# A change to a kernel

A Trainium2 kernel in Tile. Each change is traced through the code before it is run; then its result is given, and at the end why.

## The inputs

From the reference program:

~~~python
D_MODEL = 1024
BATCH = 1
SEQ = 2048
DEPTH = 1
CHUNK = 64
D_SSM = D_MODEL // 2
SSM_GROUP = 16
N_SSM_GROUPS = D_SSM // SSM_GROUP
SSM_STATE = 64
D_RWKV = D_MODEL // 2
RWKV_HEAD = 64
N_RWKV_HEADS = D_RWKV // RWKV_HEAD
DECAY_LORA = 64
AAA_LORA = 64
GATE_LORA = 128
D_RWKV_IN = 3 * D_RWKV + GATE_LORA + DECAY_LORA + AAA_LORA
D_IN = D_SSM + D_RWKV_IN + 2 * D_MODEL
D_FF = 4 * D_MODEL
RMS_EPS = 1e-6
GN_EPS = 64e-5
L2_EPS = 1e-12
MIN_NEG_REAL = -1e-4
kernel_name = "hybrid_s5_rwkv7_gated_block"
_first_inputs = setup_inputs
_narrow_inputs = setup_inputs
~~~

The reference program's inputs, by name, type and shape:

~~~text
x: float32 [1, 2048, 1024]
norm1_g: float32 [1, 1024]
w_in: float32 [1, 1024, 4352]
lam_re: float32 [1, 32, 64]
lam_im: float32 [1, 32, 64]
log_dt: float32 [1, 32]
b_re: float32 [1, 32, 64, 16]
b_im: float32 [1, 32, 64, 16]
c_re: float32 [1, 32, 16, 64]
c_im: float32 [1, 32, 16, 64]
d_skip: float32 [1, 512]
w_glu: float32 [1, 512, 512]
b_glu: float32 [1, 512]
mu_rwkv: float32 [1, 1792]
w0: float32 [1, 512]
w2: float32 [1, 64, 512]
a0: float32 [1, 512]
a2: float32 [1, 64, 512]
g2: float32 [1, 128, 512]
k_k: float32 [1, 512]
k_a: float32 [1, 512]
r_k: float32 [1, 8, 64]
lnx_g: float32 [1, 512]
lnx_b: float32 [1, 512]
w_branch: float32 [1, 1024, 1024]
w_out: float32 [1, 1024, 1024]
norm2_g: float32 [1, 1024]
w_ff1: float32 [1, 1024, 4096]
w_ff2: float32 [1, 4096, 1024]
norm_f_g: float32 [1024]
~~~

## The kernel

This version passes the check below. Parts that the changes do not touch are left out, as marked.

~~~python
import math
from contextlib import ExitStack
import numpy as np
import concourse.bass as bass
import concourse.tile as tile
from concourse import mybir
from concourse._compat import with_exitstack
F32 = mybir.dt.float32
F32R = mybir.dt.float32r
U32 = mybir.dt.uint32
I32 = mybir.dt.int32
ACTF = mybir.ActivationFunctionType
ALU = mybir.AluOpType
PSUM = bass.MemoryType.PSUM
DRAM = bass.MemoryType.DRAM
S = 2048
DM = 1024
NK = DM // 128
WT = 512
NW = S // WT
KAPPA = math.exp(-0.5)
VEC = ["norm1_g", "mu_rwkv", "norm2_g", "b_glu", "w0", "a0", "k_k", "k_a", "r_k", "lnx_g", "lnx_b"]
VEC_N = {"norm1_g": 8, "mu_rwkv": 14, "norm2_g": 8}
VOFF = {}
# ... lines 25 to 28 left out
NVEC = _o
CST = [("ident", 128), ("r7", 16), ("bo", 128), ("bo64", 128), ("cent", 128), ("msi", 128),
       ("lvl", 320), ("i64", 64), ("rst", 512)]
COFF = {}
# ... lines 33 to 36 left out
NCST = _o
NCST_A = 144
def shape_constants():
    c = np.zeros((128, NCST), np.float32)
    def put(n, a):
        o, w = COFF[n]
        c[:, o:o + w] = a
# ... lines 44 to 58 left out
    put("rst", np.tile((np.arange(128) % 64 != 0).astype(np.float32), 4)[None, :])
    return np.concatenate([c, lv[0].astype(np.float32)], 1)
NCST_T = NCST + 64
def weave(main, *others, ratio=1):
    others = [g for g in others if g is not None]
    for _ in main:
        for _ in range(ratio):
            for g in list(others):
                if next(g, StopIteration) is StopIteration:
                    others.remove(g)
    for g in others:
        for _ in g:
            pass
def robin(*gens):
    gens = [g for g in gens if g is not None]
    live = [g for g in gens if not getattr(g, "side", False)]
    while live:
        for g in list(gens):
            if next(g, StopIteration) is StopIteration:
                gens.remove(g)
                if g in live:
                    live.remove(g)
class Side:
    side = True
    def __init__(self, g):
        self.g = g
    def __next__(self):
        return next(self.g)
    def __iter__(self):
        return self
class Late:
    def __init__(self, n=1):
        self.q, self.n = [], n
    def put(self, f):
        self.q.append(f)
        while len(self.q) > self.n:
            self.q.pop(0)()
    def flush(self):
        while self.q:
            self.q.pop(0)()
def mm3(nc, ps, wh, wl, xh, xl, start, stop):
    nc.tensor.matmul(ps, wh, xl, start=start, stop=False)
    nc.tensor.matmul(ps, wl, xh, start=False, stop=False)
    nc.tensor.matmul(ps, wh, xh, start=False, stop=stop)
class Net:
    pass
def split_const(x, n):
    parts = []
    for i in range(n):
        if i < n - 1:
            m, e = math.frexp(x)
            p = math.ldexp(round(m * 512), e - 9)
        else:
            p = x
        parts.append(p)
        x -= p
    return parts
def rms_scale(nc, pool, K, xt, name, sq):
    ss = pool.tile([128, 1], F32, tag="ss", name=f"ss{name}")
    nc.scalar.activation(sq, xt, ACTF.Square, accum_out=ss)
    rs = pool.tile([128, 1], F32, tag="rs", name=f"rs{name}")
    nc.gpsimd.tensor_scalar(rs, ss, 1.0 / DM, 1e-6, op0=ALU.mult, op1=ALU.add)
    rq = pool.tile([128, 1], F32, tag="rq", name=f"rq{name}")
    nc.gpsimd.tensor_tensor(rq, rs, K.mhalf, op=ALU.pow)
    return rq
def s5_stream(tc, nc, K, io, u_d, z_d, pool, ps):
    NP = 2
    st = pool.tile([128, 32], F32, name="lam")
    nc.sync.dma_start(st, io["lam"])
    ldt = pool.tile([128, 16], F32, name="ldt")
    for e in range(2):
        nc.sync.dma_start(ldt[64 * e:64 * e + 64, :], io["ldt"][e:e + 1, :].partition_broadcast(64))
    bc = pool.tile([128, 4, 16, 16], F32, name="bc")
    nc.sync.dma_start(bc, io["bc"])
    dsk = pool.tile([128, 512], F32, name="dsk")
    nc.sync.dma_start(dsk, io["dsk"].partition_broadcast(128))
    yield
    def t16(n):
        return pool.tile([128, 16], F32, name=n)
    V = nc.vector
# ... lines 139 to 141 left out
    MAGIC = 12582912.0
    en, er, ep, ex = t16("en"), t16("er"), t16("ep"), t16("ex")
    ei = [pool.tile([128, 16], I32, name=f"ei{i}") for i in range(2)]
# ... lines 145 to 148 left out
        V.tensor_scalar(en, en, MAGIC, None, op0=ALU.add)
        V.tensor_scalar(en, en, MAGIC, None, op0=ALU.subtract)
# ... lines 151 to 156 left out
        V.tensor_scalar(ep, ep, 1.0, None, op0=ALU.add)
        V.tensor_scalar(ex, en, -126.0, 127.0, op0=ALU.max, op1=ALU.min)
        V.tensor_tensor(en, en, ex, op=ALU.subtract)
# ... lines 160 to 167 left out
    V.tensor_tensor(al, lr, dt, op=ALU.mult)
    V.tensor_tensor(th, li, dt, op=ALU.mult)
# ... lines 170 to 172 left out
    V.tensor_scalar(kq, kq, MAGIC, None, op0=ALU.add)
    V.tensor_scalar(kq, kq, MAGIC, None, op0=ALU.subtract)
    cur = th
    for part in split_const(2.0 * math.pi, 4):
        V.scalar_tensor_tensor(r0, kq, -part, cur, op0=ALU.mult, op1=ALU.add)
        cur = r0
# ... lines 179 to 185 left out
    PW = pool.tile([128, 2, 9, 16], F32, name="PW")
    PR = pool.tile([128, 2, 9, 16], F32, name="PR")
    A8 = pool.tile([128, 2, 16, 16], F32, name="A8")
    NI = pool.tile([128, 2, 16, 16], F32, name="NI")
# ... lines 190 to 194 left out
    def cmul(orr, oi, ar, ai, br, bi):
        V.tensor_tensor(c1, ai, bi, op=ALU.mult)
        V.tensor_tensor(c2, ai, br, op=ALU.mult)
        V.tensor_tensor(orr, ar, br, op=ALU.mult)
        V.tensor_tensor(oi, ar, bi, op=ALU.mult)
        V.tensor_tensor(orr, orr, c1, op=ALU.subtract)
        V.tensor_tensor(oi, oi, c2, op=ALU.add)
# ... lines 202 to 213 left out
    V.tensor_tensor(den, lr, lr, op=ALU.mult)
    V.tensor_tensor(c1, li, li, op=ALU.mult)
    V.tensor_tensor(den, den, c1, op=ALU.add)
    V.reciprocal(den, den)
    V.tensor_scalar(xm1, PW[:, 0, 1, :], 1.0, None, op0=ALU.subtract)
    V.tensor_tensor(c1, xm1, lr, op=ALU.mult)
    V.tensor_tensor(c2, PW[:, 1, 1, :], li, op=ALU.mult)
    V.tensor_tensor(c1, c1, c2, op=ALU.add)
    V.tensor_tensor(qr, c1, den, op=ALU.mult)
    V.tensor_tensor(c1, PW[:, 1, 1, :], lr, op=ALU.mult)
    V.tensor_tensor(c2, xm1, li, op=ALU.mult)
    V.tensor_tensor(c1, c1, c2, op=ALU.subtract)
    V.tensor_tensor(qi, c1, den, op=ALU.mult)
    bb = pool.tile([128, 2, 16, 16], F32, name="bb")
    t256 = pool.tile([128, 16, 16], F32, tag="tg", name="t256")
# ... lines 229 to 236 left out
    CB = pool.tile([128, 2, NP, 2, 16], F32, name="CB")
    FB = pool.tile([128, 2, NP, 2, 8, 16], F32, name="FB")
    X = pool.tile([128, 2, NP, 257], F32, name="X")
    TZ = pool.tile([128, 8, 2 * NP, 16], F32, name="TZ")
# ... lines 241 to 245 left out
    def s5ps(n):
        return ps.tile([128, 512], F32, tag="s5", name=n)
    def prev_x(c0):
        return X[:, :, :, c0:c0 + 128]
    for q in range(16 // NP):
# ... lines 251 to 253 left out
        ut = pool.tile([128, 2, 8, fw], F32, tag="ut", name=f"ut{q}")
        for hf in range(2):
            nc.sync.dma_start(ut[:, hf], u_d.rearrange("(h c t) f -> h c t f", h=2, t=8)[hf, :, :, f0:f0 + fw])
        G = pool.tile([128, 2, NP, 8, 16], F32, tag="G", name=f"G{q}")
        tg = pool.tile([128, NP, 8, 16], F32, tag="tg", name=f"tg{q}")
        shp = [128, NP, 8, 16]
        def pw(a, i, lo):
            return a[:, i, lo:lo + 8, p0:p0 + NP].rearrange("p t g -> p g t").unsqueeze(3).to_broadcast(shp)
        def mb(a, i):
            return a[:, i, p0:p0 + NP, :].unsqueeze(2).to_broadcast(shp)
        V.tensor_tensor(G[:, 0], pw(PR, 0, 1), mb(bb, 0), op=ALU.mult)
        V.tensor_tensor(tg, pw(PR, 1, 1), mb(bb, 1), op=ALU.mult)
        V.tensor_tensor(G[:, 0], G[:, 0], tg, op=ALU.subtract)
        V.tensor_tensor(G[:, 1], pw(PR, 0, 1), mb(bb, 1), op=ALU.mult)
        V.tensor_tensor(tg, pw(PR, 1, 1), mb(bb, 0), op=ALU.mult)
# ... lines 269 to 273 left out
        F0 = pool.tile([128, 2, NP, 8, 16], F32, tag="F0", name=f"F0{q}")
        V.tensor_tensor(F0[:, 0], pw(PW, 0, 1), mb(bc, 2), op=ALU.mult)
        V.tensor_tensor(tg, pw(PW, 1, 1), mb(bc, 3), op=ALU.mult)
        V.tensor_tensor(F0[:, 0], F0[:, 0], tg, op=ALU.subtract)
        V.tensor_tensor(F0[:, 1], pw(PW, 1, 1), mb(bc, 2), op=ALU.mult)
        V.tensor_tensor(tg, pw(PW, 0, 1), mb(bc, 3), op=ALU.mult)
# ... lines 280 to 292 left out
        E = pool.tile([128, 2, NP, 128], F32, tag="E", name=f"E{q}")
# ... lines 294 to 299 left out
        KK = pool.tile([128, 2 * NP, 16], F32, tag="KK", name=f"KK{q}")
# ... lines 301 to 306 left out
        ug = pool.tile([128, 2, 2 * NP, 8, 16], F32, tag="ug", name=f"ug{q}")
# ... lines 308 to 310 left out
        uT = pool.tile([128, 2 * NP, 256], F32, tag="uT", name=f"uT{q}")
# ... lines 312 to 320 left out
        for g in range(NP):
            px = s5ps(f"px{q}_{g}")
            for ri in range(2):
                for e in range(2):
                    nc.tensor.matmul(px[64 * e:64 * e + 64, ri * 256:ri * 256 + 256],
                                     E[:, ri, g, 64 * e:64 * e + 64], uT[:, 2 * g + e, :], start=True, stop=True)
            nc.scalar.copy(X[:, :, g, 1:257], px.rearrange("p (r c) -> p r c", r=2))
        yield
        XB = X[:, :, :, 1:257].rearrange("p r g (b i) -> p r g b i", i=16)
        m1 = pool.tile([128, 2, NP, 16], F32, tag="m1", name=f"m1{q}")
        m2 = pool.tile([128, 2, NP, 16], F32, tag="m2", name=f"m2{q}")
        def cof(a, ri, k, n):
            return a[:, ri, k, p0:p0 + NP].unsqueeze(2).to_broadcast([128, NP, n])
        def caxpy(dst, src, k, n, d1, d2):
            for ri in range(2):
                V.tensor_tensor(d1[:, ri, :, 0:n], src[ri], cof(A8, 0, k, n), op=ALU.mult)
                V.tensor_tensor(d2[:, ri, :, 0:n], src[1 - ri], cof(NI, ri, k, n), op=ALU.mult)
            V.tensor_tensor(d1[:, :, :, 0:n], d1[:, :, :, 0:n], d2[:, :, :, 0:n], op=ALU.add)
            V.tensor_tensor(dst, dst, d1[:, :, :, 0:n], op=ALU.add)
# ... lines 340 to 347 left out
        f1 = pool.tile([128, 15, 15], F32, tag="f1", name=f"f1{q}")
        f2 = pool.tile([128, 15, 15], F32, tag="f2", name=f"f2{q}")
        for g in range(NP):
            for ri in range(2):
                def pwb(a, r):
                    return a[:, r, 0:15, p0 + g].unsqueeze(1).to_broadcast([128, 15, 15])
                def car(r):
                    return XB[:, r, g, 0:15, 15:16].to_broadcast([128, 15, 15])
# ... lines 356 to 361 left out
        zt = pool.tile([128, 2, 8, fw], F32, tag="ut", name=f"zt{q}")
        for hf in range(2):
            c0 = 128 * hf
            py = s5ps(f"py{q}_{hf}")
            for g in range(NP):
                o = g * 256
                for e in range(2):
# ... lines 369 to 371 left out
                    for ri in range(2):
                        nc.tensor.matmul(py[:, oe:oe + 128], X[:, ri, g, c0:c0 + 128],
                                         FB[:, ri, g, e].rearrange("p t m -> p (t m)"), start=False, stop=(ri == 1))
            nc.scalar.activation(zt[:, hf].rearrange("p t (g m) -> p g t m", m=16),
                                 py.rearrange("p (g t m) -> p g t m", t=8, m=16), ACTF.Gelu_apprx_tanh)
            nc.sync.dma_start(z_d.rearrange("(h c t) f -> h c t f", h=2, t=8)[hf, :, :, f0:f0 + fw], zt[:, hf])
            yield
def phase_a(tc, nc, K, io, u_d, pm_d, h_d, z_d):
    with ExitStack() as st:
        hpool = st.enter_context(tc.tile_pool(name="a_h", bufs=1))
        psm = st.enter_context(tc.tile_pool(name="a_psm", bufs=4, space=PSUM))
        pss = st.enter_context(tc.tile_pool(name="a_pss", bufs=4, space=PSUM))
        HH = [hpool.tile([128, NK, S // 2], F32R, name=f"hh{i}") for i in range(2)]
        HL = [hpool.tile([128, NK, S // 2], F32R, name=f"hl{i}") for i in range(2)]
        g1 = K.vec("norm1_g")
        with ExitStack() as s2:
            np_ = s2.enter_context(tc.tile_pool(name="a_n", bufs=2))
            wuh = np_.tile([128, 4, NK, 128], F32R, name="wuh", bufs=1)
            wul = np_.tile([128, 4, NK, 128], F32R, name="wul", bufs=1)
            def norm_window(w):
                xn = []
                for i in range(4):
                    t = 4 * w + i
                    xt = np_.tile([128, DM], F32, tag="xt", name=f"xt{t}")
                    nc.sync.dma_start(xt, io["x"][128 * t:128 * t + 128, :])
                    xs = np_.tile([128, DM], F32, tag="xn", name=f"xn{t}", bufs=5)
                    rq = rms_scale(nc, np_, K, xt, f"a{t}", xs)
                    nc.vector.tensor_scalar(xs, xt, rq, None, op0=ALU.mult)
                    xn.append(xs)
                    yield
                o = 512 * (w % 2)
                for k in range(NK):
                    pt = pss.tile([128, 512], F32, tag="s5", name=f"pt{w}_{k}")
                    for i in range(4):
                        nc.tensor.transpose(pt[:, 128 * i:128 * i + 128], xn[i][:, 128 * k:128 * k + 128], K.ident)
                    hh = HH[w // 2][:, k, o:o + 512]
                    hl = HL[w // 2][:, k, o:o + 512]
                    nc.scalar.activation(hh, pt, ACTF.Copy, scale=g1[:, k:k + 1])
                    nc.vector.scalar_tensor_tensor(hl, pt, g1[:, k:k + 1], hh, op0=ALU.mult, op1=ALU.subtract)
                    if k % 2:
                        yield
                spill.append(w)
            spill = []
            def do_spill():
                while spill:
                    w = spill.pop(0)
                    o = 512 * (w % 2)
                    nc.sync.dma_start(h_d[0, w], HH[w // 2][:, :, o:o + 512].bitcast(F32))
                    nc.sync.dma_start(h_d[1, w], HL[w // 2][:, :, o:o + 512].bitcast(F32))
            def u_half(h):
                late = Late()
                for t in range(8):
                    pu = psm.tile([128, 512], F32, tag="mm", name=f"u{h}_{t}")
# ... lines 425 to 433 left out
                    us = np_.tile([128, 512], F32, tag="us", name=f"us{h}_{t}")
                    nc.scalar.copy(us, pu)
                    late.put(lambda t=t, us=us: nc.sync.dma_start(
                        u_d.rearrange("(h c t) f -> h c t f", h=2, t=8)[h, :, t, :], us))
                    yield
                late.flush()
            def wu_load():
                for m in range(4):
                    wr = np_.tile([128, NK, 128], F32, tag="wur", name=f"wur{m}")
                    nc.sync.dma_start(wr, io["win"][m])
                    nc.vector.tensor_copy(wuh[:, m], wr)
                    nc.gpsimd.tensor_tensor(wul[:, m], wr, wuh[:, m], op=ALU.subtract)
                    yield
            weave(norm_window(0))
            weave(norm_window(1), wu_load())
            def rest():
                yield from norm_window(2)
                yield from norm_window(3)
# ... lines 452 to 454 left out
        wp = st.enter_context(tc.tile_pool(name="a_w", bufs=2))
        sp = st.enter_context(tc.tile_pool(name="a_s5", bufs=1))
        mu = K.vec("mu_rwkv")
        om = wp.tile([128, 14], F32, name="om", bufs=1)
        nc.vector.tensor_scalar(om, mu, -1.0, 1.0, op0=ALU.mult, op1=ALU.add)
        def load(m):
            wr = wp.tile([128, NK, 128], F32, tag="wr", name=f"wr{m}")
            nc.sync.dma_start(wr, io["win"][m])
            wh = wp.tile([128, NK, 128], F32R, tag="wh", name=f"wh{m}")
            wl = wp.tile([128, NK, 128], F32R, tag="wl", name=f"wl{m}")
            nc.scalar.copy(wh, wr)
            nc.gpsimd.tensor_tensor(wl, wr, wh, op=ALU.subtract)
            return wh, wl
        def dense():
            nxt = load(4)
            late = Late()
            for m in range(4, 18):
                wh, wl = nxt
                if m + 1 < 18:
                    nxt = load(m + 1)
                last = None
                i = m - 4
                for w in range(NW):
                    pp = psm.tile([128, 512], F32, tag="mm", name=f"p{m}_{w}")
                    o = 512 * (w % 2)
                    for k in range(NK):
                        mm3(nc, pp, wh[:, k], wl[:, k], HH[w // 2][:, k, o:o + 512], HL[w // 2][:, k, o:o + 512],
                            k == 0, k == NK - 1)
                        if k == 3:
                            yield
                    sg = wp.tile([128, 512], F32, tag="sg", name=f"sg{m}_{w}", bufs=3)
                    nc.scalar.activation(sg, pp, ACTF.Copy, scale=om[:, i:i + 1])
                    nc.vector.scalar_tensor_tensor(sg[:, 1:512], pp[:, 0:511], mu[:, i:i + 1], sg[:, 1:512],
                                                   op0=ALU.mult, op1=ALU.add)
                    if w:
                        nc.vector.scalar_tensor_tensor(sg[:, 0:1], last, mu[:, i:i + 1], sg[:, 0:1],
                                                       op0=ALU.mult, op1=ALU.add)
                    if w < NW - 1:
                        last = wp.tile([128, 1], F32, tag="lc", name=f"lc{m}_{w}")
                        nc.vector.tensor_copy(last, pp[:, 511:512])
                    late.put(lambda i=i, w=w, sg=sg: nc.sync.dma_start(
                        pm_d[128 * i:128 * i + 128, 512 * w:512 * w + 512], sg))
                    yield
            late.flush()
        weave(dense(), s5_stream(tc, nc, K, io, u_d, z_d, sp, pss))
def phase_b(tc, nc, K, io, pm_d, ob_d, h_d, gt_d):
    V, A, P, T = nc.vector, nc.scalar, nc.gpsimd, nc.tensor
    NS = S // 128
    with ExitStack() as st:
        cp = st.enter_context(tc.tile_pool(name="b_c", bufs=1))
        ep = st.enter_context(tc.tile_pool(name="b_e", bufs=1))
        xp = st.enter_context(tc.tile_pool(name="b_x", bufs=3))
        ip = st.enter_context(tc.tile_pool(name="b_i", bufs=1))
        gw = st.enter_context(tc.tile_pool(name="b_w", bufs=1))
        psd = st.enter_context(tc.tile_pool(name="b_pd", bufs=2, space=PSUM))
        psg = st.enter_context(tc.tile_pool(name="b_pg", bufs=2, space=PSUM))
        psi = st.enter_context(tc.tile_pool(name="b_pi", bufs=2, space=PSUM))
        psc = st.enter_context(tc.tile_pool(name="b_pc", bufs=1, space=PSUM))
        psy = st.enter_context(tc.tile_pool(name="b_py", bufs=1, space=PSUM))
        ct = cp.tile([128, NCST_T], F32, name="cstb")
        nc.sync.dma_start(ct, io["cst"])
        def cst(n):
            o, w = COFF[n]
            return ct[:, o:o + w]
# ... lines 519 to 525 left out
        lora = cp.tile([128, 512], F32, name="lora")
        nc.sync.dma_start(lora, io["lora"])
        g2 = cp.tile([128, 512], F32, name="g2")
# ... lines 529 to 531 left out
        ika = cp.tile([128, 4], F32, name="ika")
        V.tensor_scalar(ika, k_a, -1.0, 1.0, op0=ALU.mult, op1=ALU.add)
        geps = cp.tile([128, 1], F32, name="geps")
        P.memset(geps, 64e-5)
        cmid = cp.tile([128, 4, 2 * NS + 1], F32, name="cmid")
        eend = cp.tile([128, 4, 2 * NS + 1], F32, name="eend")
        gam = cp.tile([128, 4, 2 * NS + 1], F32, name="gam")
        P.memset(eend, 0.0)
        SB = [cp.tile([128, 4, 128], F32, name=f"SB{i}") for i in range(2)]
        for t in SB:
            P.memset(t, 0.0)
        def gps(n):
            return psg.tile([128, 512], F32, tag="g", name=n)
        D = [dict() for _ in range(NS)]
        def load(s):
            d = D[s]
            for i, n in enumerate(("rm", "km", "vm")):
                d[n] = xp.tile([128, 4, 128], F32, tag=n, name=f"{n}{s}", bufs=3 if n == "vm" else 2)
                nc.sync.dma_start(d[n], pm_d[512 * i:512 * i + 512, 128 * s:128 * s + 128].rearrange(
                    "(h p) t -> p h t", p=128))
            d["xl"] = ep.tile([128, 2, 128], F32, tag="xl", name=f"xl{s}", bufs=2)
            nc.sync.dma_start(d["xl"], pm_d[1536:1792, 128 * s:128 * s + 128].rearrange("(h p) t -> p h t", p=128))
        def fl(a):
            return a.rearrange("p h t -> p (h t)")
        def elem(s):
# ... lines 557 to 562 left out
            def tmp(n):
                return ep.tile([128, 4, 128], F32, tag=n, name=f"{n}{s}")
            A.activation(xl[0:64, 1, :], xl[0:64, 1, :], ACTF.Tanh)
            sg = xp.tile([128, 128], F32, tag="sgx", name=f"sgx{s}", bufs=3)
            A.activation(sg, xl[:, 0, :], ACTF.Sigmoid)
            d["sgx"] = sg
            kr = tmp("kr")
            V.tensor_tensor(kr, km, k_k.unsqueeze(2).to_broadcast([128, 4, 128]), op=ALU.mult)
# ... lines 571 to 575 left out
            sig, aa = tmp("sig"), xp.tile([128, 4, 128], F32, tag="aa", name=f"aa{s}", bufs=2)
# ... lines 577 to 594 left out
            for c in range(2):
                V.tensor_tensor(ev[:, :, c, :], ev[:, :, c, :],
                                cmid[:, :, 2 * s + c:2 * s + c + 1].to_broadcast([128, 4, 64]), op=ALU.subtract)
            P.tensor_copy(eend[:, :, 2 * s + 1:2 * s + 3], ev[:, :, :, 63])
            P.tensor_tensor(sig, e1, sig, op=ALU.subtract)
            ga = gam[:, :, 2 * s:2 * s + 2]
            P.tensor_tensor(ga, eend[:, :, 2 * s:2 * s + 2], cm, op=ALU.add)
# ... lines 602 to 605 left out
            for h in range(4):
                kf = ep.tile([128, 128], F32, tag=f"kf{h}", name=f"kf{s}_{h}")
# ... lines 608 to 612 left out
            AR = xp.tile([128, 4, 2, 128], F32, tag="AR", name=f"AR{s}")
# ... lines 614 to 635 left out
            kt = xp.tile([128, 4, 128], F32, tag="kt", name=f"kt{s}", bufs=2)
            V.tensor_tensor(fl(kt), fl(km), fl(e3), op=ALU.mult)
            d["kt"] = kt
            bv = xp.tile([128, 4, 128], F32, tag="bv", name=f"bv{s}", bufs=3)
# ... lines 640 to 642 left out
        def inv(s):
            d = D[s]
            AR, bt, kt, vm = d["AR"], d["bt"], d["kt"], d["vm"]
            VU = ip.tile([128, 2, 512], F32, tag="VU", name=f"VU{s}", bufs=2)
            KB = ip.tile([128, 2, 512], F32, tag="KB", name=f"KB{s}", bufs=2)
            TM = [ip.tile([128, 4, 2, 2, 64], F32, tag=f"TM{c}", name=f"TM{c}_{s}", bufs=2) for c in range(2)]
# ... lines 649 to 662 left out
            Y = ip.tile([128, 8, 64], F32, tag="Y", name=f"Y{s}", bufs=2)
            X = ip.tile([128, 8, 64], F32, tag="X", name=f"X{s}", bufs=1)
# ... lines 665 to 671 left out
            for c in range(2):
                oc = slice(64 - 64 * c, 128 - 64 * c)
                A.copy(VU[oc, c, :], vp[oc, :])
            for c in range(2):
                tc_ = slice(64 * c, 64 * c + 64)
# ... lines 677 to 680 left out
            for c in range(2):
# ... lines 682 to 684 left out
                for h in range(4):
                    T.matmul(kp[oc, 128 * h:128 * h + 128], kt[:, h, tc_], K.ident, start=True, stop=True)
                    T.matmul(kp[tc_, 128 * h:128 * h + 128], bt[:, h, tc_], K.ident, start=True, stop=True)
                A.copy(KB[:, c, :], kp)
            for _ in levels(s, (2,)):
                yield
# ... lines 691 to 697 left out
            MV = ip.tile([128, 512], F32, tag="MV", name=f"MV{s}", bufs=2)
            A.copy(MV, mv)
            d["MV"] = MV
            for _ in levels(s, (4, 8, 16, 32)):
                yield
        def levels(s, bs):
            d = D[s]
            TM, X, Y = d["TM"], d["X"], d["Y"]
            for b in bs:
                pp = psi.tile([128, 512], F32, tag="i", name=f"P{s}_{b}")
                for c in range(2):
                    tc_ = slice(64 * c, 64 * c + 64)
                    for h in range(8):
                        T.matmul(pp[tc_, 64 * h:64 * h + 64], TM[c][tc_, h // 2, h % 2, 0, :], X[tc_, h, :],
                                 start=True, stop=True)
                Ps = ip.tile([128, 8, 64], F32, tag="Ps", name=f"Ps{s}_{b}", bufs=2)
                A.copy(Ps.rearrange("p h t -> p (h t)"), pp)
                yield
                dp = psi.tile([128, 512], F32, tag="i", name=f"D{s}_{b}")
# ... lines 717 to 725 left out
        def chain(s):
            d = D[s]
            AR, VU, KB, TM, Y, MV = d["AR"], d["VU"], d["KB"], d["TM"], d["Y"], d["MV"]
            yp = psy.tile([128, 512], F32, tag="y", name=f"y{s}")
            for c in range(2):
# ... lines 731 to 733 left out
                rp = psc.tile([128, 512], F32, tag="c", name=f"R{n}")
                for h in range(4):
                    T.matmul(rp[tc_, 128 * h:128 * h + 128], AR[:, h, 0, tc_], S0[:, h, :], start=True, stop=True)
                R = ip.tile([128, 512], F32, tag="R", name=f"Rs{n}", bufs=2)
                V.tensor_tensor(R[tc_, :], rp[tc_, :], MV[tc_, :], op=ALU.add)
                yield
                up = psc.tile([128, 512], F32, tag="c", name=f"U{n}")
                for h in range(8):
                    T.matmul(up[tc_, 64 * h:64 * h + 64], Y[tc_, h, :], R[tc_, 64 * h:64 * h + 64],
                             start=True, stop=True)
                A.copy(VU[tc_, c, :], up[tc_, :])
                yield
                if n < 2 * NS - 1:
                    sp = psc.tile([128, 512], F32, tag="c", name=f"S{n}")
# ... lines 748 to 767 left out
            ys = ip.tile([128, 512], F32, tag="ys", name=f"ys{s}", bufs=2)
            A.copy(ys, yp)
            y2 = ip.tile([128, 512], F32, tag="y2", name=f"y2{s}")
            A.activation(y2, yp, ACTF.Square)
# ... lines 772 to 780 left out
            yield
            gp = gps(f"gt{s}")
            for h in range(4):
                T.matmul(gp[:, 128 * h:128 * h + 128], g2[:, 128 * h:128 * h + 128], d["sgx"], start=True, stop=True)
            bv = d["bv"]
            for h in range(4):
# ... lines 787 to 789 left out
            yield
            V.tensor_tensor(ys, ys, gp, op=ALU.mult)
            nc.sync.dma_start(ob_d[:, 128 * s:128 * s + 128].rearrange("(h p) t -> p h t", p=128),
                              ys.rearrange("p (h t) -> p h t", h=4))
            D[s] = None
        def gates():
            late = Late()
            def loadw(m):
                wr = gw.tile([128, NK, 128], F32, tag="wr", name=f"gwr{m}")
                nc.sync.dma_start(wr, io["win"][18 + m % 16])
                wh = gw.tile([128, NK, 128], F32R, tag="wh", name=f"gwh{m}", bufs=2)
                wl = gw.tile([128, NK, 128], F32R, tag="wl", name=f"gwl{m}", bufs=2)
                A.copy(wh, wr)
                P.tensor_tensor(wl, wr, wh, op=ALU.subtract)
                return wh, wl
            nxt = None
            for w in range(NW):
                hs = []
                for k in range(NK):
                    r = []
                    for i in range(2):
                        t = gw.tile([128, 512], F32R, tag=f"h{i}{k}", name=f"gh{w}_{i}{k}")
                        nc.sync.dma_start(t.bitcast(F32), h_d[i, w, :, k, :])
                        r.append(t)
                    hs.append(r)
                if nxt is None:
                    nxt = loadw(0)
                for _ in range(5):
                    yield
                for m in range(16):
                    wh, wl = nxt
                    j = 16 * w + m
                    if j + 1 < 16 * NW:
                        nxt = loadw(j + 1)
                    pp = psd.tile([128, 512], F32, tag="d", name=f"gp{j}")
                    for k in range(NK):
                        mm3(nc, pp, wh[:, k], wl[:, k], hs[k][0], hs[k][1], k == 0, k == NK - 1)
                        if k % 2 and k < NK - 1:
                            yield
                    sg = gw.tile([128, 512], F32, tag="sg", name=f"gs{j}", bufs=2)
                    A.copy(sg, pp)
                    late.put(lambda m=m, w=w, sg=sg: nc.sync.dma_start(
                        gt_d[128 * m:128 * m + 128, 512 * w:512 * w + 512], sg))
                    yield
            late.flush()
        gg = Side(gates())
        for i in range(NS + 2):
# ... lines 837 to 839 left out
        for _ in gg:
            pass
def phase_c(tc, nc, K, io, z_d, oa_d, ob_d, gt_d, x1_d):
    V, A, P, T = nc.vector, nc.scalar, nc.gpsimd, nc.tensor
    with ExitStack() as st:
        psm = st.enter_context(tc.tile_pool(name="c_m", bufs=4, space=PSUM))
        pso = st.enter_context(tc.tile_pool(name="c_o", bufs=4, space=PSUM))
        wp = st.enter_context(tc.tile_pool(name="c_w", bufs=1))
        wbh = wp.tile([128, 8, NK, 128], F32R, name="wbh")
        wbl = wp.tile([128, 8, NK, 128], F32R, name="wbl")
        def load_wbr():
            for f in range(8):
                wr = wp.tile([128, NK, 128], F32, tag="wr", name=f"wbr{f}", bufs=2)
                nc.sync.dma_start(wr, io["wbr"][f])
                A.copy(wbh[:, f], wr)
                P.tensor_tensor(wbl[:, f], wr, wbh[:, f], op=ALU.subtract)
                yield
        with ExitStack() as s2:
            gp = s2.enter_context(tc.tile_pool(name="c_g", bufs=2))
            wr = gp.tile([128, 4, 512], F32, name="wgr", bufs=1)
            nc.sync.dma_start(wr, io["wglu"])
            wgh = gp.tile([128, 4, 512], F32R, name="wgh", bufs=1)
            wgl = gp.tile([128, 4, 512], F32R, name="wgl", bufs=1)
            A.copy(wgh, wr)
            V.tensor_tensor(wgl, wr, wgh, op=ALU.subtract)
            bg = K.vec("b_glu")
            def loadz(w):
                zs = []
                for i in range(4):
                    zt = gp.tile([128, 512], F32, tag="zt", name=f"zt{w}_{i}", bufs=8)
                    nc.sync.dma_start(zt, z_d[512 * w + 128 * i:512 * w + 128 * i + 128, :])
                    zs.append(zt)
                return zs
            def tr(w, zs):
                z32 = gp.tile([128, 4, 512], F32, tag="z32", name=f"z32{w}")
                zh = gp.tile([128, 4, 512], F32R, tag="zh", name=f"zh{w}")
                zl = gp.tile([128, 4, 512], F32R, tag="zl", name=f"zl{w}")
                for k in range(4):
                    pt = pso.tile([128, 512], F32, tag="o", name=f"zt{w}_{k}")
                    for i in range(4):
                        T.transpose(pt[:, 128 * i:128 * i + 128], zs[i][:, 128 * k:128 * k + 128], K.ident)
                    A.copy(zh[:, k], pt)
                    V.tensor_copy(z32[:, k], pt)
                    P.tensor_tensor(zl[:, k], z32[:, k], zh[:, k], op=ALU.subtract)
                return z32, zh, zl
            def glu():
                zs = loadz(0)
                cur = tr(0, zs)
                nz = loadz(1)
                for w in range(NW):
                    z32, zh, zl = cur
                    if w + 1 < NW:
                        cur = tr(w + 1, nz)
                        if w + 2 < NW:
                            nz = loadz(w + 2)
                    for m in range(4):
                        pp = psm.tile([128, 512], F32, tag="m", name=f"g{w}_{m}")
                        for k in range(4):
                            ws = slice(128 * m, 128 * m + 128)
                            mm3(nc, pp, wgh[:, k, ws], wgl[:, k, ws], zh[:, k], zl[:, k], k == 0, k == 3)
                        sg = gp.tile([128, 512], F32, tag="sg", name=f"sg{w}_{m}")
                        A.activation(sg, pp, ACTF.Sigmoid, bias=bg[:, m:m + 1])
                        V.tensor_tensor(sg, sg, z32[:, m], op=ALU.mult)
                        nc.sync.dma_start(oa_d[128 * m:128 * m + 128, 512 * w:512 * w + 512], sg)
                        yield
            weave(glu(), load_wbr())
        xp = st.enter_context(tc.tile_pool(name="c_x", bufs=2))
        def loado(w):
            r = []
            ts = slice(512 * w, 512 * w + 512)
            for i, src in enumerate((oa_d, ob_d)):
                t = xp.tile([128, 4, 512], F32, tag="or", name=f"or{w}_{i}")
                nc.sync.dma_start(t, src[:, ts].rearrange("(k p) t -> p k t", p=128))
                r.append(t)
            return r
        def splito(w, r):
            oh = xp.tile([128, 8, 512], F32R, tag="oh", name=f"oh{w}", bufs=1)
            ol = xp.tile([128, 8, 512], F32R, tag="ol", name=f"ol{w}", bufs=1)
            for i in range(2):
                for k in range(4):
                    A.copy(oh[:, 4 * i + k], r[i][:, k])
                    V.tensor_tensor(ol[:, 4 * i + k], r[i][:, k], oh[:, 4 * i + k], op=ALU.subtract)
            return oh, ol
        def loadg(f, w):
            ts = slice(512 * w, 512 * w + 512)
            r = []
            for i in range(2):
                t = xp.tile([128, 512], F32, tag=f"g{i}", name=f"g{i}_{w}_{f}", bufs=2)
                nc.sync.dma_start(t, gt_d[1024 * i + 128 * f:1024 * i + 128 * f + 128, ts])
                r.append(t)
            return r
        def loadw(n, k):
            wr = xp.tile([128, 512], F32, tag="wor", name=f"wor{n}_{k}", bufs=2)
            nc.sync.dma_start(wr, io["wout"][n % 2, k])
            wh = xp.tile([128, 512], F32R, tag="woh", name=f"woh{n}_{k}", bufs=3)
            wl = xp.tile([128, 512], F32R, tag="wol", name=f"wol{n}_{k}", bufs=3)
            A.copy(wh, wr)
            P.tensor_tensor(wl, wr, wh, op=ALU.subtract)
            return wh, wl
        raw = loado(0)
        gts = loadg(0, 0)
        for w in range(NW):
            oh, ol = splito(w, raw)
            if w + 1 < NW:
                raw = loado(w + 1)
            mh = [xp.tile([128, 512], F32R, tag=f"mh{f}", name=f"mh{w}_{f}", bufs=1) for f in range(8)]
            ml = [xp.tile([128, 512], F32R, tag=f"ml{f}", name=f"ml{w}_{f}", bufs=1) for f in range(8)]
            for f in range(8):
                g = gts
                if f < 7 or w + 1 < NW:
                    gts = loadg((f + 1) % 8, w + (f + 1) // 8)
                t = []
                for i in range(2):
                    pp = psm.tile([128, 512], F32, tag="m", name=f"b{w}_{f}_{i}")
                    for k in range(4):
                        kk = 4 * i + k
                        mm3(nc, pp, wbh[:, f, kk], wbl[:, f, kk], oh[:, kk], ol[:, kk], k == 0, k == 3)
                    A.activation(g[i], g[i], ACTF.Sigmoid)
                    V.tensor_tensor(g[i], g[i], pp, op=ALU.mult)
                P.tensor_tensor(g[0], g[0], g[1], op=ALU.add)
                A.copy(mh[f], g[0])
                V.tensor_tensor(ml[f], g[0], mh[f], op=ALU.subtract)
                if f == 6:
                    nw = loadw(0, 0)
                if f == 7:
                    nw2 = loadw(0, 1)
            for n in range(2):
                po = [pso.tile([128, 512], F32, tag="o", name=f"o{w}_{n}_{i}") for i in range(4)]
                for k in range(8):
                    wh, wl = nw
                    nw = nw2
                    j = 8 * n + k + 2
                    if j < 16:
                        nw2 = loadw(j // 8, j % 8)
                    for i in range(4):
                        mm3(nc, po[i], mh[k][:, 128 * i:128 * i + 128], ml[k][:, 128 * i:128 * i + 128], wh, wl,
                            k == 0, k == 7)
                for i in range(4):
                    t0 = 512 * w + 128 * i
                    xt = xp.tile([128, 512], F32, tag="xt", name=f"xt{w}_{n}_{i}", bufs=2)
                    nc.sync.dma_start(xt, io["x"][t0:t0 + 128, 512 * n:512 * n + 512])
                    V.tensor_tensor(xt, xt, po[i], op=ALU.add)
                    nc.sync.dma_start(x1_d[t0:t0 + 128, 512 * n:512 * n + 512], xt)
def phase_d(tc, nc, K, io, x1_d, out):
    V, A, P, T = nc.vector, nc.scalar, nc.gpsimd, nc.tensor
    HS = S // 2
    NT = HS // 128
    FB = 2
    NF = 32
    with ExitStack() as st:
        ps1 = st.enter_context(tc.tile_pool(name="d_1", bufs=4, space=PSUM))
        ps2 = st.enter_context(tc.tile_pool(name="d_2", bufs=4, space=PSUM))
        hp = st.enter_context(tc.tile_pool(name="d_h", bufs=1))
        wp = st.enter_context(tc.tile_pool(name="d_w", bufs=2))
        xp = st.enter_context(tc.tile_pool(name="d_x", bufs=2))
        g2 = K.vec("norm2_g")
        nfg = hp.tile([128, DM], F32, name="nfg")
        nc.sync.dma_start(nfg, io["nfg"].partition_broadcast(128))
        def load1(m):
            wr = wp.tile([128, NK, 128], F32, tag="w1r", name=f"w1r{m}", bufs=1)
            nc.sync.dma_start(wr, io["w1"][m % NF])
            wh = wp.tile([128, NK, 128], F32R, tag="w1h", name=f"w1h{m}")
            wl = wp.tile([128, NK, 128], F32R, tag="w1l", name=f"w1l{m}")
            A.copy(wh, wr)
            P.tensor_tensor(wl, wr, wh, op=ALU.subtract)
            return wh, wl
        def load2(m):
            wr = wp.tile([128, DM], F32, tag="w2r", name=f"w2r{m}", bufs=1)
            nc.sync.dma_start(wr, io["w2"][m % NF])
            wh = wp.tile([128, DM], F32R, tag="w2h", name=f"w2h{m}", bufs=3)
            wl = wp.tile([128, DM], F32R, tag="w2l", name=f"w2l{m}", bufs=3)
            A.copy(wh, wr)
            V.tensor_tensor(wl, wr, wh, op=ALU.subtract)
            return wh, wl
        n1 = load1(0)
        for half in range(2):
            acc = []
            hh = [hp.tile([128, NK, 512], F32R, tag=f"hh{i}", name=f"hh{half}_{i}") for i in range(2)]
            hl = [hp.tile([128, NK, 512], F32R, tag=f"hl{i}", name=f"hl{half}_{i}") for i in range(2)]
            for wi in range(2):
                xn = []
                for i in range(4):
                    t = 4 * wi + i
                    ac = hp.tile([128, DM], F32, tag=f"acc{t}", name=f"acc{half}_{t}")
                    r0 = half * HS + 128 * t
                    nc.sync.dma_start(ac, x1_d[r0:r0 + 128, :])
                    xs = xp.tile([128, DM], F32, tag="xn", name=f"dxn{half}_{t}", bufs=4)
                    rq = rms_scale(nc, xp, K, ac, f"d{half}_{t}", xs)
                    V.tensor_scalar(xs, ac, rq, None, op0=ALU.mult)
                    acc.append(ac)
                    xn.append(xs)
                for k in range(NK):
                    pt = ps2.tile([128, 512], F32, tag="2", name=f"dpt{half}_{wi}_{k}")
                    for i in range(4):
                        T.transpose(pt[:, 128 * i:128 * i + 128], xn[i][:, 128 * k:128 * k + 128], K.ident)
                    A.activation(hh[wi][:, k], pt, ACTF.Copy, scale=g2[:, k:k + 1])
                    V.scalar_tensor_tensor(hl[wi][:, k], pt, g2[:, k:k + 1], hh[wi][:, k], op0=ALU.mult,
                                           op1=ALU.subtract)
            def ff1(m):
                nonlocal n1
                wh, wl = n1
                gm = half * NF + m
                if gm + 1 < 2 * NF:
                    n1 = load1(gm + 1)
                mh = hp.tile([128, HS], F32R, tag=f"mh{m % (2 * FB)}", name=f"mh{gm}")
                ml = hp.tile([128, HS], F32R, tag=f"ml{m % (2 * FB)}", name=f"ml{gm}")
                for wi in range(2):
                    pp = ps1.tile([128, 512], F32, tag="1", name=f"f{gm}_{wi}")
                    for k in range(NK):
                        mm3(nc, pp, wh[:, k], wl[:, k], hh[wi][:, k], hl[wi][:, k], k == 0, k == NK - 1)
                    r = xp.tile([128, 512], F32, tag="r", name=f"r{gm}_{wi}")
                    A.activation(r, pp, ACTF.Relu)
                    ws = slice(512 * wi, 512 * wi + 512)
                    P.tensor_tensor(r, r, r, op=ALU.mult)
                    A.copy(mh[:, ws], r)
                    V.tensor_tensor(ml[:, ws], r, mh[:, ws], op=ALU.subtract)
                return mh, ml
            def ff2(mids, ws2, last):
                for t in range(NT):
                    tsl = slice(128 * t, 128 * t + 128)
                    for n in range(2):
                        ns = slice(512 * n, 512 * n + 512)
                        pp = ps2.tile([128, 512], F32, tag="2", name=f"s{half}_{t}_{n}")
                        for j in range(FB):
                            mm3(nc, pp, mids[j][0][:, tsl], mids[j][1][:, tsl], ws2[j][0][:, ns], ws2[j][1][:, ns],
                                j == 0, j == FB - 1)
                        V.tensor_tensor(acc[t][:, ns], acc[t][:, ns], pp, op=ALU.add)
                    if last:
                        jk = xp.tile([128, DM], F32, tag="xn", name=f"jk{half}_{t}", bufs=4)
                        rq = rms_scale(nc, xp, K, acc[t], f"e{half}_{t}", jk)
                        V.scalar_tensor_tensor(acc[t], acc[t], rq, nfg, op0=ALU.mult, op1=ALU.mult)
                        r0 = half * HS + 128 * t
                        nc.sync.dma_start(out[r0:r0 + 128, :], acc[t])
            NB = NF // FB
# ... lines 1074 to 1080 left out
def setup(tc, nc, st, io):
    K = Net()
    cp = st.enter_context(tc.tile_pool(name="glob", bufs=1))
    ca = cp.tile([128, NCST_A], F32, name="csta")
    nc.sync.dma_start(ca, io["cst"][:, 0:NCST_A])
    vec = cp.tile([128, NVEC], F32, name="vec")
# ... lines 1087 to 1089 left out
    K.mhalf = cp.tile([128, 1], F32, name="mhalf")
    nc.gpsimd.memset(K.mhalf, -0.5)
    K.vec = lambda n: vec[:, VOFF[n]:VOFF[n] + VEC_N.get(n, 4)]
    return K
def lay_out(inputs):
# ... lines 1095 to 1097 left out
    def cols(a):
        return a.reshape(-1, 128).T
    o["x"] = c(f["x"].reshape(S, DM))
    o["vec"] = c(np.concatenate([cols(f[n].reshape(-1)) for n in VEC], 1))
    o["win"] = c(f["w_in"][0].reshape(8, 128, 34, 128).transpose(2, 1, 0, 3))
    o["wglu"] = c(f["w_glu"][0].reshape(4, 128, 512).transpose(1, 0, 2))
    o["wbr"] = c(f["w_branch"][0].reshape(8, 128, 8, 128).transpose(2, 1, 0, 3))
    o["wout"] = c(f["w_out"][0].reshape(8, 128, 2, 512).transpose(2, 0, 1, 3))
# ... lines 1106 to 1110 left out
    def ep(a):
        return a.reshape(16, 128, 16).transpose(1, 0, 2)
# ... lines 1113 to 1120 left out
def tile_hybrid_block(ctx: ExitStack, tc: tile.TileContext, io: dict, out: bass.AP):
    nc = tc.nc
    dp = ctx.enter_context(tc.tile_pool(name="dram", bufs=1, space=DRAM))
    u_d = dp.tile([S, 512], F32, name="u_d")
    pm_d = dp.tile([1792, S], F32, name="pm_d")
    gt_d = dp.tile([2 * DM, S], F32, name="gt_d")
    h_d = dp.tile([2, NW, 128, NK, WT], F32, name="h_d")
    z_d = dp.tile([S, 512], F32, name="z_d")
    ob_d = dp.tile([512, S], F32, name="ob_d")
    oa_d = dp.tile([512, S], F32, name="oa_d")
    x1_d = dp.tile([S, DM], F32, name="x1_d")
    with tc.manual_schedule():
        K = setup(tc, nc, ctx, io)
        phase_a(tc, nc, K, io, u_d, pm_d, h_d, z_d)
        phase_b(tc, nc, K, io, pm_d, ob_d, h_d, gt_d)
        phase_c(tc, nc, K, io, z_d, oa_d, ob_d, gt_d, x1_d)
        phase_d(tc, nc, K, io, x1_d, out)
_OUTS = [((S, DM), 'float32')]
def kernel(**inputs):
# ... lines 1140 to 1143 left out
    arrays, io = {}, {}
    for name, a in laid.items():
        arrays[f"in_{name}_dram"] = a
        io[name] = nc.dram_tensor(f"in_{name}_dram", a.shape, mybir.dt.from_np(a.dtype), kind="ExternalInput").ap()
    out = nc.dram_tensor("out_0_dram", _OUTS[0][0], F32, kind="ExternalOutput").ap()
# ... lines 1149 to 1153 left out
~~~

## The check

Each version is built for the chip and then run in the instruction-level simulator with its race detector on. The run must end, and the outputs must be finite and agree with the reference within bounds. A version can fail by a data race, a semaphore race, a deadlock, NaN or inf, wrong values, a read of memory that it has not written, or a refusal by the build. The simulator fills memory that was never written with NaN and refuses most reads of bytes that still belong to an earlier tile. Tile gives a tile its slot at its first write; tiles of one tag take their slots in the order in which the code first writes them, while other ready work may be reordered; a deadlock over slots is found when the kernel is built. The race detector takes semaphore waits and drains, with what follows from them, as order. Queue order serves between TensorE's matmuls and transposes, except in the row-tile case below; on another engine it does not order a compute instruction's write after an earlier compute instruction's read, whatever the distance. It also counts as data races, when nothing orders them, two engines on one PSUM bank and 32-partition quadrant, reads included; two matmuls from different row tiles of one tiling mode into one bank and quadrant; and two Pool instructions in which different Q7 cores both read or both write the same 16 partitions, the cores being counted from each operand's start partition. A wait on an engine's compute instruction covers its earlier compute instructions. Most reads of SBUF or PSUM bytes last written under another tensor's name are refused, padding included.

## Change 1, to the kernel above

~~~diff
--- before.py
+++ after.py
@@ -842,11 +842,12 @@
 def phase_c(tc, nc, K, io, z_d, oa_d, ob_d, gt_d, x1_d):
     V, A, P, T = nc.vector, nc.scalar, nc.gpsimd, nc.tensor
     with ExitStack() as st:
-        psm = st.enter_context(tc.tile_pool(name="c_m", bufs=4, space=PSUM))
-        pso = st.enter_context(tc.tile_pool(name="c_o", bufs=4, space=PSUM))
+        psm = st.enter_context(tc.tile_pool(name="c_m", bufs=8, space=PSUM))
         wp = st.enter_context(tc.tile_pool(name="c_w", bufs=1))
         wbh = wp.tile([128, 8, NK, 128], F32R, name="wbh")
         wbl = wp.tile([128, 8, NK, 128], F32R, name="wbl")
+        def bank(n):
+            return psm.tile([128, 512], F32, tag="m", name=n)
         def load_wbr():
             for f in range(8):
                 wr = wp.tile([128, NK, 128], F32, tag="wr", name=f"wbr{f}", bufs=2)
@@ -857,11 +858,8 @@
         with ExitStack() as s2:
             gp = s2.enter_context(tc.tile_pool(name="c_g", bufs=2))
             wr = gp.tile([128, 4, 512], F32, name="wgr", bufs=1)
-            nc.sync.dma_start(wr, io["wglu"])
             wgh = gp.tile([128, 4, 512], F32R, name="wgh", bufs=1)
             wgl = gp.tile([128, 4, 512], F32R, name="wgl", bufs=1)
-            A.copy(wgh, wr)
-            V.tensor_tensor(wgl, wr, wgh, op=ALU.subtract)
             bg = K.vec("b_glu")
             def loadz(w):
                 zs = []
@@ -875,34 +873,43 @@
                 zh = gp.tile([128, 4, 512], F32R, tag="zh", name=f"zh{w}")
                 zl = gp.tile([128, 4, 512], F32R, tag="zl", name=f"zl{w}")
                 for k in range(4):
-                    pt = pso.tile([128, 512], F32, tag="o", name=f"zt{w}_{k}")
+                    pt = bank(f"zt{w}_{k}")
                     for i in range(4):
                         T.transpose(pt[:, 128 * i:128 * i + 128], zs[i][:, 128 * k:128 * k + 128], K.ident)
                     A.copy(zh[:, k], pt)
                     V.tensor_copy(z32[:, k], pt)
                     P.tensor_tensor(zl[:, k], z32[:, k], zh[:, k], op=ALU.subtract)
                 return z32, zh, zl
+            late = Late(2)
             def glu():
                 zs = loadz(0)
+                for k in range(4):
+                    nc.sync.dma_start(wr[:, k], io["wglu"][:, k])
+                nz = loadz(1)
                 cur = tr(0, zs)
-                nz = loadz(1)
+                for k in range(4):
+                    A.copy(wgh[:, k], wr[:, k])
+                    V.tensor_tensor(wgl[:, k], wr[:, k], wgh[:, k], op=ALU.subtract)
+                yield
                 for w in range(NW):
                     z32, zh, zl = cur
-                    if w + 1 < NW:
-                        cur = tr(w + 1, nz)
-                        if w + 2 < NW:
-                            nz = loadz(w + 2)
                     for m in range(4):
-                        pp = psm.tile([128, 512], F32, tag="m", name=f"g{w}_{m}")
+                        pp = bank(f"g{w}_{m}")
                         for k in range(4):
                             ws = slice(128 * m, 128 * m + 128)
                             mm3(nc, pp, wgh[:, k, ws], wgl[:, k, ws], zh[:, k], zl[:, k], k == 0, k == 3)
-                        sg = gp.tile([128, 512], F32, tag="sg", name=f"sg{w}_{m}")
+                        sg = gp.tile([128, 512], F32, tag="sg", name=f"sg{w}_{m}", bufs=4)
                         A.activation(sg, pp, ACTF.Sigmoid, bias=bg[:, m:m + 1])
                         V.tensor_tensor(sg, sg, z32[:, m], op=ALU.mult)
-                        nc.sync.dma_start(oa_d[128 * m:128 * m + 128, 512 * w:512 * w + 512], sg)
+                        late.put(lambda w=w, m=m, sg=sg: nc.sync.dma_start(
+                            oa_d[128 * m:128 * m + 128, 512 * w:512 * w + 512], sg))
+                        if m == 1 and w + 1 < NW:
+                            cur = tr(w + 1, nz)
+                            if w + 2 < NW:
+                                nz = loadz(w + 2)
                         yield
             weave(glu(), load_wbr())
+            late.flush()
         xp = st.enter_context(tc.tile_pool(name="c_x", bufs=2))
         def loado(w):
             r = []
@@ -936,21 +943,22 @@
             A.copy(wh, wr)
             P.tensor_tensor(wl, wr, wh, op=ALU.subtract)
             return wh, wl
-        raw = loado(0)
+        late = Late(4)
+        cur = splito(0, loado(0))
         gts = loadg(0, 0)
         for w in range(NW):
-            oh, ol = splito(w, raw)
+            oh, ol = cur
             if w + 1 < NW:
                 raw = loado(w + 1)
             mh = [xp.tile([128, 512], F32R, tag=f"mh{f}", name=f"mh{w}_{f}", bufs=1) for f in range(8)]
             ml = [xp.tile([128, 512], F32R, tag=f"ml{f}", name=f"ml{w}_{f}", bufs=1) for f in range(8)]
+            wq = []
             for f in range(8):
                 g = gts
                 if f < 7 or w + 1 < NW:
                     gts = loadg((f + 1) % 8, w + (f + 1) // 8)
-                t = []
                 for i in range(2):
-                    pp = psm.tile([128, 512], F32, tag="m", name=f"b{w}_{f}_{i}")
+                    pp = bank(f"b{w}_{f}_{i}")
                     for k in range(4):
                         kk = 4 * i + k
                         mm3(nc, pp, wbh[:, f, kk], wbl[:, f, kk], oh[:, kk], ol[:, kk], k == 0, k == 3)
@@ -959,27 +967,37 @@
                 P.tensor_tensor(g[0], g[0], g[1], op=ALU.add)
                 A.copy(mh[f], g[0])
                 V.tensor_tensor(ml[f], g[0], mh[f], op=ALU.subtract)
-                if f == 6:
-                    nw = loadw(0, 0)
-                if f == 7:
-                    nw2 = loadw(0, 1)
+                if f == 3:
+                    late.flush()
+                if f >= 6:
+                    wq.append(loadw(0, f - 6))
+            if w + 1 < NW:
+                cur = splito(w + 1, raw)
             for n in range(2):
-                po = [pso.tile([128, 512], F32, tag="o", name=f"o{w}_{n}_{i}") for i in range(4)]
+                po = [bank(f"o{w}_{n}_{i}") for i in range(4)]
+                xs = []
                 for k in range(8):
-                    wh, wl = nw
-                    nw = nw2
+                    wh, wl = wq.pop(0)
                     j = 8 * n + k + 2
                     if j < 16:
-                        nw2 = loadw(j // 8, j % 8)
+                        wq.append(loadw(j // 8, j % 8))
+                    if k == 4:
+                        late.flush()
+                    if k >= 4:
+                        i = k - 4
+                        t0 = 512 * w + 128 * i
+                        xt = xp.tile([128, 512], F32, tag="xt", name=f"xt{w}_{n}_{i}", bufs=4)
+                        nc.sync.dma_start(xt, io["x"][t0:t0 + 128, 512 * n:512 * n + 512])
+                        xs.append(xt)
                     for i in range(4):
                         mm3(nc, po[i], mh[k][:, 128 * i:128 * i + 128], ml[k][:, 128 * i:128 * i + 128], wh, wl,
                             k == 0, k == 7)
                 for i in range(4):
                     t0 = 512 * w + 128 * i
-                    xt = xp.tile([128, 512], F32, tag="xt", name=f"xt{w}_{n}_{i}", bufs=2)
-                    nc.sync.dma_start(xt, io["x"][t0:t0 + 128, 512 * n:512 * n + 512])
-                    V.tensor_tensor(xt, xt, po[i], op=ALU.add)
-                    nc.sync.dma_start(x1_d[t0:t0 + 128, 512 * n:512 * n + 512], xt)
+                    V.tensor_tensor(xs[i], xs[i], po[i], op=ALU.add)
+                    late.put(lambda t0=t0, n=n, xt=xs[i]: nc.sync.dma_start(
+                        x1_d[t0:t0 + 128, 512 * n:512 * n + 512], xt))
+        late.flush()
 def phase_d(tc, nc, K, io, x1_d, out):
     V, A, P, T = nc.vector, nc.scalar, nc.gpsimd, nc.tensor
     HS = S // 2
~~~

### Trace

**Step 1. The hunks, in order.**
- Pools: `c_m` goes from 4 to 8 buffers, `c_o` goes, and `bank(n)` gives a `[128, 512]` F32 tile under tag `"m"`.
- GLU weights: the whole-tile DMA, copy and subtract of `wr`, `wgh`, `wgl` move into `glu()`, cut by `k`.
- `tr`: `pt` comes from `bank`.
- `glu`: a new `late = Late(2)`, `loadz(1)` before `tr(0, zs)`, an extra `yield`, `tr(w + 1, nz)` moved after `m == 1`, `sg` at `bufs=4`, the `oa_d` stores deferred, `late.flush()` after `weave`.
- Branch part: `Late(4)`, `splito(w + 1, raw)` moved to after the f loop, `nw`/`nw2` replaced by list `wq`, `pp` from `bank`.
- Output part: `po` from `bank`, the `xt` loads moved to k = 4..7 with `bufs=4`, the `x1_d` stores deferred, a last `late.flush()`.

**Step 2. PSUM space and rotation.** One F32 tile of 512 columns is 2 KiB, one bank, so 8 buffers take 16 KiB per partition, which is all of PSUM. `phase_b` opens its PSUM pools under its own `ExitStack`, closed before `phase_c`. `phase_d` opens its pools after `phase_c`'s stack closes. So eight banks are available.

Does some first write need a bank whose last reader is issued later? First writes in `glu`: zt0_0..3 (banks 0–3), g0_0 and g0_1 (4, 5), zt1_0..3 (6, 7, 0, 1), g0_2 (2), and so on. Each `zt` bank is read by `A.copy` and `V.tensor_copy` in the same trip, each `g` bank by its Sigmoid. In the f loop each `pp` is read by the multiply right after it. The `po` group keeps four banks open over k = 0..7, and nothing calls `bank` within that loop (`loadw` and the x loads use none). At most four are held, and every reader of a reused bank stands earlier in the code.

**Step 3. Accumulation in the shared pool.** Can one group's start clear another's bits? Every group owns a whole bank: `po[i]` for i = 0..3 are four tiles, each with `k == 0` as its only start and `k == 7` as its last. The Trainium skill's PSUM page confines a `first_mm` clear to the one bank holding the output. All operands span 128 partitions, so no second row tile arises. The two engines reading `pt` read one tile, for which the code's dependency tracking orders same-bank pairs. No conflict here.

**Step 4. GLU weights.** Who writes `wr[:, k]` before it is read? `nc.sync.dma_start(wr[:, k], io["wglu"][:, k])` for k = 0..3 fills all four `[128, 512]` slices. The source is laid out by `.transpose(1, 0, 2)` as `[128, 4, 512]`, so the slices match. Then `A.copy(wgh[:, k], wr[:, k])` and the subtract into `wgl[:, k]` cover all k before the first `mm3`. The name `wr` in `glu` resolves to the tile of `phase_c`; `load_wbr` and `loadw` have their own local `wr`. Nothing unwritten is read.

**Step 5. z tiles.** `zt` has 8 slots. `loadz(0)` takes 0–3 and `loadz(1)` 4–7. After w = 0, m = 1, `tr(1, nz)` is issued, then `loadz(2)` takes 0–3, whose readers are the transposes of `tr(0)`, already issued. At w = 1, `tr(2)` then `loadz(3)` takes 4–7, read by `tr(1)`. At w = 2, `tr(3)` runs and w + 2 = 4 loads nothing; at w = 3 nothing is called.

Does replacing `cur` at m = 1 spoil m = 2, 3? `z32, zh, zl = cur` was unpacked at the top of the trip, so the old tiles stay in use. `tr(2)` at w = 1 reuses slot 0 of z32/zh/zl, whose readers (w = 0, all four m) came earlier. Two slots suffice.

**Step 6. Deferred `oa_d` stores.** With `Late(2)`, the store of `sg` number j is issued at put j + 2. `sg` number j + 4 is the next in that slot, and its Sigmoid comes after put j + 3. The store therefore precedes the rewriting in issue, and the tile dependency supplies the wait on it. For j = 0: store at put 2, rewrite at tile 4. For the last two, 14 and 15, `late.flush()` stands inside `with ... s2`, before `gp` closes and before `loado(0)` reads `oa_d`. The lambda binds `w`, `m`, `sg` by default arguments. The later rebinding `late = Late(4)` happens after `glu` has ended. All 16 stores precede the first load.

**Step 7. Weave.** `glu` yields 17 times and `load_wbr` 8, so f = 0..7 are all loaded during the GLU; `weave` would drain any rest. `wbh`/`wbl` are full before the first branch matmul.

**Step 8. `or`, `oh`, `ol`.** `splito(0, loado(0))` reads both `or` tiles before `loado(1)` overwrites them at w = 0. `oh`/`ol` have one slot. Does `splito(1, raw)` wait for something later? Its previous readers are the branch matmuls of w = 0, f = 0..7, all issued before it; the output matmuls read `mh`/`ml` instead. At w = 2, `loado(3)` follows `splito(2)`; at w = 3 both guards are false, and `oh, ol = cur` holds the split for w = 3. No cycle.

**Step 9. `wq`.** Two entries enter at f = 6, 7. At n = 0, k = 0 entry 0 is popped and j = 2 is loaded: three live, three slots. At k = 1, j = 3 takes entry 0's slot, whose matmuls were issued at k = 0. At n = 1, k = 5, j = 15 is the last load. Loads: 2 + 14 = 16; pops: 16. The list is empty for the next w.

**Step 10. `xt` and `x1_d`.** w = 0, n = 0: k = 4..7 load four tiles into four slots, then four adds and four puts leave the queue at length 4, none issued. n = 1, k = 4: `late.flush()` issues these four stores before `xt0_1_0` is loaded over the first slot. At w = 1, the flush at f = 3 issues n = 1's stores, and the one at n = 0, k = 4 finds an empty queue. The last four leave by the final `late.flush()`, before `phase_d` reads `x1_d`. The inner reuse of `i` is harmless, since `xs` is filled in order 0..3 and `xt=xs[i]` is bound at the put.

**Step 11. SBUF.** `sg` adds 4 KiB and `xt` 4 KiB. The branch part holds about 72 (`c_w`) + 112 (`c_x`) = 184 KiB plus small globals, over 20 KiB below the usable 208. The GLU part is about 168 KiB.

**Step 12. Operands and left-out lines.** No new kind of operation appears: ACT and DVE read PSUM, Pool reads SBUF only, and F32R tiles are still written by copy and subtract. The omitted part of `setup` is unaffected; the hunks of `phase_c` are printed.

**Step 13. Weighing.** No place led to a failure. The riskiest new access is the `xt` load over a slot whose store was deferred; `if k == 4: late.flush()` ahead of that load closes it. The next is `loado(0)` after deferred `oa_d` stores, closed by the flush after `weave`. The forecast is that this version will pass.

Verdict before the run: it passes the check (chance of passing: 92 in 100).

### Result

The version passed the check.

## Why change 1 passed

A near version deadlocked:

~~~text
DeadlockException: Deadlock detected!
Tile xt0_1_0_16772 (needed by I-16773, InstDMACopy from kernel.py::988) is waiting for a slot of tag 'xt' of pool 'c_x' (bufs=4); all of that tag's slots are held by xt0_0_0_16612, xt0_0_1_16632, xt0_0_2_16652, xt0_0_3_16672.
If the tiles on a line above must be live at the same time, raise bufs= for their tag or give some of them another tag.
  line 1165, in kernel: with tile.TileContext(nc) as tc:
~~~

From that version to this one:

~~~diff
--- before.py
+++ after.py
@@ -982,4 +982,6 @@
                     if j < 16:
                         wq.append(loadw(j // 8, j % 8))
+                    if k == 4:
+                        late.flush()
                     if k >= 4:
                         i = k - 4
~~~

The tightest place is tag `xt`: `bufs=4`, with stores deferred through `late = Late(4)`. `put` issues a store only when the queue exceeds four entries. At w = 0, n = 0 the four adds put four stores, so none is issued. At n = 1, k = 4 the code loads `xt0_1_0`, a fifth tile, and every slot still belongs to a tile whose store has not been written into the program. The added `if k == 4: late.flush()` stands ahead of that load and issues the four stores, so the slots can be freed in code order.

The near version lacks those two lines. The next call to release a store would be the first `late.put` after the n = 1 loop, which comes later than the load that needs the slot. The message names this state: `xt0_1_0_16772` waits for tag `xt` of pool `c_x`, all of whose slots are held by `xt0_0_0` to `xt0_0_3`. The `f == 3` flush does not help there, since it runs before n = 0. In the earlier kernel `bufs=2` sufficed because each store directly followed its add.

The check says that tiles of one tag are first written in code order. A slot stays held until every access of its tile is done, so under `tc.manual_schedule()`, where `nc.sync` issues its DMAs in the order written, a store on `nc.sync` written after the `nc.sync` load that waits for the slot comes too late, as the message shows.

On a chip. No chip run of this version is shown, and a pass in the simulator leaves that open.

The trace in hindsight. The forecast was right. Step 10 decided it: it counts four loads, a queue of length 4 with none issued, and the flush at n = 1, k = 4 before the slot is reused. The near version's message confirms that count and names the same five tiles. Step 12 left the omitted lines of `setup` aside. The pass leaves no open doubt in the PSUM, `wq`, `sg` or `oh`/`ol` rotations for this build and simulator.

To carry over. When stores are deferred through a queue under `tc.manual_schedule()`, on the same engine as the loads, check that the queue's depth plus the tiles loaded before its next release does not exceed the tag's `bufs`; otherwise the store of the tile in a slot must stand before the load that reuses that slot, as the flush does here.
